# A change to a kernel

A Trainium2 kernel in raw Bass. Each change is traced through the code before it is run; then its result is given, and at the end why.

## The inputs

From the reference program:

~~~python
D_MODEL = 1024
BATCH = 1
SEQ = 256
DEPTH = 2
SC_WIDTH = D_MODEL // 2
SC_KERNEL = 3
MLA_HEADS = 8
MLA_NOPE = 64
MLA_ROPE = 32
MLA_V = 64
MLA_Q_RANK = 384
MLA_KV_RANK = 256
ROPE_BASE = 10000.0
Q_BLOCK = 128
IN_COLS = 3 * SC_WIDTH + MLA_Q_RANK + MLA_KV_RANK + MLA_ROPE
MIX_WIDTH = SC_WIDTH + MLA_HEADS * MLA_V
CONF_KERNEL = 31
CONF_WIDTH = D_MODEL
D_FF = 4 * D_MODEL
N_EVEN = (DEPTH + 1) // 2
N_ODD = DEPTH // 2
EPS = 1e-6
DEPTH_2 = 1
HEAD_DIM = 64
ROPE_THETA = 10000.0
NORM_EPS = 1e-6
NEG_INF = -1e30
DIFF_HEADS = 4
DIFF_V_DIM = 2 * HEAD_DIM
DIFF_WIDTH = DIFF_HEADS * DIFF_V_DIM
NSA_HEADS = 8
NSA_KV_GROUPS = 2
NSA_HEADS_PER_GROUP = NSA_HEADS // NSA_KV_GROUPS
NSA_WIDTH = NSA_HEADS * HEAD_DIM
KV_COLS = NSA_KV_GROUPS * HEAD_DIM
CMP_BLOCK = 32
CMP_STRIDE = 16
CMP_HIDDEN = 4 * HEAD_DIM
SLC_BLOCK = 64
SLC_TOPK = 16
WINDOW = 512
NSA_Q_BLOCK = 64
N_BRANCHES = 3
MIX_WIDTH_2 = DIFF_WIDTH + NSA_WIDTH
_drawn_inputs = setup_inputs
def setup_inputs(seed=0):
    out = dict(first_inputs(seed))
    for name, value in second_inputs(seed + 1).items():
        if name != "x":
            out[name + "_2"] = value
    return out
def setup_inputs(seed=0):
    import zlib
    import numpy as np
    out = dict(_drawn_inputs(seed))
    spreads = {}
    factors = {'even_q_norm': 8.0,
     'even_kv_norm': 7.534,
     'odd_b_pw1': 3.904,
     'odd_ln_b': 4.138,
     'lambda_q1_2': 200.0,
     'lambda_q2_2': 8.0,
     'lambda_k2_2': 8.0,
     'diff_subln_2': 3.244,
     'k_cmp_pos_2': 64.0,
     'v_cmp_pos_2': 4.585,
     'ffn_post_norm_2': 3.014,
     'lambda_k1_2': 8.0,
     'k_cmp_w1_2': 5.223,
     'k_cmp_w2_2': 5.025}
    for name, (base, spread) in spreads.items():
        noise = np.random.default_rng([zlib.crc32(name.encode()), seed]).standard_normal(out[name].shape)
        drawn = base * np.exp(spread * noise) if base else spread * noise
        out[name] = jnp.asarray(drawn.astype(out[name].dtype))
    for name, factor in factors.items():
        out[name] = (out[name] * factor).astype(out[name].dtype)
    return out
~~~

## The kernel

This version passes the check below. Parts that the changes do not touch are left out, as marked.

~~~python
from contextlib import ExitStack
import numpy as np
import concourse.bass as bass
from concourse import mybir
F32 = mybir.dt.float32
F32R = mybir.dt.float32r
BF16 = mybir.dt.bfloat16
I32 = mybir.dt.int32
ALU = mybir.AluOpType
ACT = mybir.ActivationFunctionType
AX = mybir.AxisListType.X
ds = bass.ds
P = 128
T = 256
M = T // P
D = 1024
KD = D // P
# ... lines 18 to 32 left out
HD = 64
DH = 4
LAM_INIT = 0.8 - 0.6 * float(np.exp(-0.3 * 0))
FF = 2816
FF_BLOCKS = FF // 256
PIECE = 2048
RING = 4
FF_RING = 3
C_ID, C_CAUSAL = 0, 128
# ... lines 42 to 45 left out
C_END = 632
# ... lines 47 to 52 left out
def shape_constants():
# ... lines 54 to 84 left out
    both = np.arange(FFT) < FFT - 2
    for i, (first, end) in enumerate(SPANS):
        at = tokens[i] - (first - CONV_PAD)
        inside = (at >= 0) & (at < FFT)
        c[:, C_FWD + i * P:C_FWD + (i + 1) * P] = np.where(inside[:, None], wave(is_sin, at), 0.0)
        at = tokens[i] - first
# ... lines 91 to 105 left out
FIRST = {}
_n = 0
for _name, _count in STAGES:
    FIRST[_name] = _n
# ... lines 110 to 115 left out
        self.eng, self.sem, self.count, self.turn, self.per = eng, sem, 0, None, 0
    def link(self, ins):
        self.count += 1
        ins.then_inc(self.sem, 1)
        self.eng.wait_ge(self.sem, self.count if self.turn is None else self.turn * self.per + self.count)
    def enter(self, turn, per):
        self.turn, self.per, self.at = turn, per, self.count
# ... lines 123 to 125 left out
        self.turn = None
def two_blocks(nc, a, out):
    with ExitStack() as ctx:
# ... lines 129 to 131 left out
        def S(name):
            if name not in sems:
                sems[name] = ctx.enter_context(nc.semaphore(name))
            return sems[name]
        raw = [sb(f"raw{i}", [P, PIECE]) for i in range(RING)]
        w_hi = [sb(f"w_hi{i}", [P, PIECE], F32R) for i in range(RING)]
        w_lo = [sb(f"w_lo{i}", [P, PIECE], F32R) for i in range(RING)]
        x = sb("x_res", [P, M, D])
        act_hl = sb("act_hl", [P, KD, 2 * T], F32R)
# ... lines 141 to 143 left out
        cst = sb("cst", [P, C_END])
# ... lines 145 to 148 left out
        ident = cst[:, C_ID:C_ID + P]
# ... lines 150 to 228 left out
        SCALE_LATER = (1, 3)
        junk = AR(0, M, D)
        gain_rows = AR(2048, P, p=KD)
        post_1, pre_1 = AR(4608, D), AR(7176, D)
        both_gains = (gain[0][:, :], AR(8200, D))
        gain_col = st[:, 176:176 + KD]
# ... lines 235 to 249 left out
        Z_GROUPS = ((0, 1), (1, 1), (2, 2), (4, 2), (6, 2))
# ... lines 251 to 262 left out
        ps = ctx.enter_context(nc.psum_tensor("ps", [P, 8, 512], F32))
        ACC, UP = 0, 4
# ... lines 265 to 268 left out
        def tall_out(bank, m, width=1024):
            return ps[:, bank + 2 * m:bank + 2 * m + 2, :].rearrange("p b n -> p (b n)")[:, 0:width]
        def turned(bank, k0, n):
            v = ps[:, bank:bank + 4, :].rearrange("p b (h t) -> p (b h) t", h=2)
            return v[:, k0:k0 + n, :]
        TILE_STEP = (4, 4)
        TILE_LOWS = sum(KD // n for n in TILE_STEP)
        def z_bank(k):
            return ps[:, UP + k % 4, T * (k // 4):T * (k // 4) + T]
        def turned_tile(bank, m, j):
# ... lines 279 to 284 stand in the diff
            return kcv[64 * par:64 * par + 64, :, part, 0:256]
        def turned_windows(par):
            return ps[64 * par:64 * par + 64, ACC + 2:ACC + 4, :].rearrange("p a (i q) -> p a i q", q=2)[:, :, :, par]
        pos_cols = col[:, 0, VC["kpos"]:VC["kpos"] + 32].rearrange("p (a j) -> p a j", a=2)
# ... lines 289 to 300 left out
        piece = {}
# ... lines 302 to 319 left out
        for c, (n0, n) in enumerate(W2C):
            for j in range(4):
                k0, kn, c0, cn = (4 * (j % 2), 4, n0 + 512 * (j // 2), 512) if c == 2 else (2 * j, 2, n0, n)
# ... lines 323 to 328 left out
        def back(n):
            return RING if n < FIRST["ffn"] + FF_RING else FF_RING
# ... lines 331 to 341 left out
        def pv(tile, n):
            k, w = piece[n][0:2]
            return tile[slot_of(n)][:, 0:k * w].rearrange("p (k n) -> p k n", k=k)
        with nc.Block() as block:
            @block.sync
            def _(sp):
                def load(n):
                    k, w, srcs = piece[n]
                    if n >= back(n):
                        sp.wait_ge(S("w_split"), n - back(n) + 1)
                    dst = pv(raw, n)
                    for i, src in enumerate(srcs):
                        part = w // len(srcs)
                        sp.dma_start(dst[:, :, i * part:(i + 1) * part], src).then_inc(S(f"landed{slot_of(n)}"), 16)
                def load_gain(s, src):
                    if s >= 4:
                        sp.wait_ge(S("gain_used"), max(s, 6) - 3)
                    sp.dma_start(gain[s % 4][:, :], src.partition_broadcast(P)).then_inc(S(f"gain{s % 4}"), 16)
# ... lines 360 to 371 stand in the diff
                    sp.dma_start(dst, src).then_inc(S(sem), 16)
                small(cst[:, P:C_END], a["shape_constants"][:, P:C_END])
                for name, src in (("ln_g", a["odd_ln_g"][0]), ("ln_b", a["odd_ln_b"][0])):
                    n = src.shape[0] // P
                    small(rows[VC[name]:VC[name] + n, 0, :], src.rearrange("(k p) -> k p", p=P), "rows_in")
                small(rows[VC["sc"]:VC["sc"] + 12, 0, :], a["even_sc_kernel"][0].rearrange("t (c p) -> (t c) p", p=P),
                      "rows_in")
                for name, src in (("kpos", a["k_cmp_pos_2"][0]), ("vpos", a["v_cmp_pos_2"][0])):
                    small(rows[VC[name]:VC[name] + 16, 0, :], src.rearrange("(j q) d -> j (q d)", q=2), "rows_in")
                sp.dma_start(posi[:, :], a["positions"][0].rearrange("(m p) -> p m", p=P),
                              allow_slow_non_contiguous=True).then_inc(S("small"), 16)
                sp.dma_start(subln, a["diff_subln_2"][0].rearrange("(p o) -> p o", o=1),
                              allow_slow_non_contiguous=True).then_inc(S("small"), 16)
# ... lines 385 to 399 left out
                def load_in_loop(n, i, per, src, cols=None):
                    slot = n % RING if per == 4 else (n - FIRST["ffn"]) % FF_RING
                    sp.wait_ge(S("w_split"), i * per + (n - (RING if per == 4 else FF_RING) + 1))
# ... lines 403 to 405 left out
                    sp.dma_start(dst, src).then_inc(S(f"landed{slot}"), 16)
                def load_conv():
# ... lines 408 to 414 left out
                    sp.wait_ge(S("bias_zero"), 1)
# ... lines 416 to 448 left out
                f0 = FIRST["ffn"]
# ... lines 450 to 457 left out
                sp.wait_ge(S("pe_piece"), f0)
                load_gain(11, gains[11])
                n = N_PIECES - 1
                sp.wait_ge(S("w_split"), n - FF_RING + 1)
                sp.dma_start(raw[slot_of(n)][:, :].rearrange("p (k n) -> p k n", k=2),
                             w_down[:, 2 * FF_BLOCKS - 2:2 * FF_BLOCKS, :]).then_inc(S(f"landed{slot_of(n)}"), 16)
                for m in range(M):
                    for h in range(2):
                        sp.wait_ge(S("x_new"), 4 * 5 + 2 * m + h + 1)
                        sp.dma_start(out[0, m * P:(m + 1) * P, 512 * h:512 * h + 512], x[:, m, 512 * h:512 * h + 512])\
                            .then_inc(S("stored"), 16)
                sp.wait_ge(S("stored"), 16 * 2 * M)
            @block.gpsimd
            def _(gp):
                me = Steps(gp, S("pool_step"))
                cursor = [0]
                def hi(n):
                    gp.wait_ge(S(f"landed{slot_of(n)}"), landed_at(n))
                    if n >= back(n):
                        gp.wait_ge(S("pe_piece"), n - back(n) + 1)
                    w = width_of(n)
                    gp.tensor_scalar(w_hi[slot_of(n)][:, 0:w], raw[slot_of(n)][:, 0:w], 1.0, 0.0,
                                     ALU.mult, ALU.add).then_inc(S("w_hi"), 1)
                def hi_until(n):
                    while cursor[0] <= min(n, N_PIECES - 1):
                        hi(cursor[0])
                        cursor[0] += 1
                def hi_in_loop(n, turn, per):
                    each = landed_at(n + per) - landed_at(n)
                    gp.wait_ge(S(f"landed{slot_of(n)}"), turn * each + landed_at(n))
                    gp.wait_ge(S("pe_piece"), turn * per + (n - back(n) + 1))
# ... lines 489 to 503 stand in the diff
                    gp.wait_ge(S("ssq"), squares[0])
                    h = sums[:, 2 * m:2 * m + 1]
                    me.link(gp.tensor_scalar(h, h, sums[:, 2 * m + 1:2 * m + 2], eps, ALU.add, ALU.add))
                    gp.tensor_tensor(dst[:, m:m + 1], h, mhalf[:, 0:1], ALU.pow).then_inc(S("rstd"), 1)
                def next_eps(m):
# ... lines 509 to 511 left out
                    me.link(gp.tensor_scalar(h, h, ssx[:, 2 * m + 1:2 * m + 2], EPS, ALU.add, ALU.add))
# ... lines 513 to 520 left out
                def boundary(s, last):
# ... lines 522 to 524 left out
                    if s in SCALE_LATER:
# ... lines 526 to 529 left out
                        gp.wait_ge(S("w_hi"), cursor[0])
# ... lines 531 to 534 left out
                    if s == 4:
                        cursor[0] = last + 3
                        gp.wait_ge(S("w_hi"), cursor[0])
# ... lines 538 to 540 left out
                    else:
                        hi_until(last + 2)
                        row_rsqrt(rs_post, ssh, 1, eps[1])
                        row_rsqrt(rs_pre, ssx, 1)
                        cursor[0] = min(last + 4, FIRST["ffn"] + 2) + 1
                        gp.wait_ge(S("w_hi"), cursor[0])
                def first_rsqrt(m):
                    gp.wait_ge(S("first_sq"), 2 * m + 2)
# ... lines 549 to 562 stand in the diff
                me.link(gp.tensor_tensor(ss4, ss4, eps4, ALU.add))
                gp.tensor_tensor(rs4, ss4, mhalf[:, 0:4], ALU.pow).then_inc(S("lat_rstd"), 1)
                gp.wait_ge(S("first_rows"), 1)
                for i, (gate, row) in enumerate(((gate_b, first_row), (gate_c, first_row_2))):
                    gp.wait_ge(S("wide_read"), 2 * i + 2)
# ... lines 568 to 571 left out
                def mlp(n0, s):
# ... lines 573 to 576 left out
                    gp.wait_ge(S("w_hi"), cursor[0])
# ... lines 578 to 583 left out
                gp.wait_ge(S("w_hi"), cursor[0])
                boundary(1, FIRST["mlp0"] - 1)
                mlp(FIRST["mlp0"], 0)
                gp.wait_ge(S("w_hi"), cursor[0])
# ... lines 588 to 620 left out
                me.link(gp.tensor_scalar(ss8, ss8, 1.0 / P, EPS, ALU.mult, ALU.add))
                me.link(gp.tensor_tensor(rs8, ss8, mhalf, ALU.pow))
                for i in range(8):
                    ins = gp.tensor_scalar(od[:, i, :], od[:, i, :], rs8[:, i:i + 1], None, ALU.mult)
                ins.then_inc(S("o_normed"), 1)
                cursor[0] = FIRST["w_out_2"] + 4
# ... lines 627 to 633 stand in the diff
                        each = 32 if (q - f0 - 2) % 3 < 2 else 16
                        gp.wait_ge(S(f"landed{slot_of(q)}"), i * each + base)
                        gp.wait_ge(S("pe_piece"), i * 3 + (q - FF_RING + 1))
                        gp.sem_inc(S("pool_turn"), 1)
                        gp.tensor_scalar(w_hi[slot_of(q)][:, :], raw[slot_of(q)][:, :], 1.0, 0.0,
                                         ALU.mult, ALU.add).then_inc(S("w_hi"), 1)
                cursor[0] = f0 + 3 * (FF_BLOCKS - 1)
                hi_until(N_PIECES)
# ... lines 642 to 644 left out
            def _(dve):
                me = Steps(dve, S("dve_step"))
                link = me.link
                tt, stt, tsc = dve.tensor_tensor, dve.scalar_tensor_tensor, dve.tensor_scalar
                cursor = [0]
                def lo(n, turn=0, per=0):
                    w = width_of(n)
                    dve.wait_ge(S("w_hi"), turn * per + n + 1)
                    tt(w_lo[slot_of(n)][:, 0:w], raw[slot_of(n)][:, 0:w],
                       w_hi[slot_of(n)][:, 0:w].bitcast(F32), ALU.subtract).then_inc(S("w_split"), 1)
# ... lines 655 to 658 left out
                def lo_half(n, half):
# ... lines 660 to 662 left out
                    dve.wait_ge(S("w_hi"), n + 1)
# ... lines 664 to 670 left out
                def piece_done(n, turn=0, per=0):
                    dve.wait_ge(S("pe_piece"), turn * per + n + 1)
                def act_lo(src, k0, n, count, scale=1.0):
                    dve.wait_ge(S("act_hi"), count)
                    dst, high = act_hl[:, k0:k0 + n, T:2 * T], act_hl[:, k0:k0 + n, 0:T].bitcast(F32)
                    if scale == 1.0:
                        tt(dst, src, high, ALU.subtract).then_inc(S("act_lo"), 1)
                    else:
                        stt(dst, src, scale, high, ALU.mult, ALU.subtract).then_inc(S("act_lo"), 1)
                norms, rsts, outs, ssqs = [0], [0], [0], [0]
                his = [0]
# ... lines 682 to 699 left out
                def pre_tile_1(g):
                    dve.wait_ge(S(f"gain{g % 4}"), 16 * (g // 4 + 1))
                    stt(pre_1, x[:, 1, :], rs_pre[:, 1:2], gain[g % 4][:, :], ALU.mult, ALU.mult).then_inc(S("pre_1"), 1)
# ... lines 703 to 709 left out
                def add_pre_half(s, h):
                    dve.wait_ge(S("gained_1"), 2 * SCALE_LATER.index(s) + h + 1)
# ... lines 712 to 740 left out
                def low_half(m, bank, k0):
                    n = TILE_STEP[m]
                    his[0] += 1
                    dve.wait_ge(S("act_hi"), his[0])
                    k = slice(k0, k0 + n)
                    tt(act_hl[:, k, T + m * P:T + (m + 1) * P], turned_part(bank, m, k0, n),
                       act_hl[:, k, m * P:(m + 1) * P].bitcast(F32), ALU.subtract).then_inc(S("act_lo"), 1)
# ... lines 748 to 750 left out
                def boundary_later(s, last):
                    g, at, base = norms[0], SCALE_LATER.index(s), ssqs[0]
# ... lines 753 to 757 left out
                    dve.wait_ge(S("ssq"), base + 3)
# ... lines 759 to 761 left out
                    dve.wait_ge(S("ssq"), base + 4)
# ... lines 763 to 797 left out
                def rope(dst, src, cos, sin, ta, tb, half):
                    idx = (slice(None),) * (len(dst.shape) - 1)
                    first, second = idx + (slice(0, half),), idx + (slice(half, 2 * half),)
# ... lines 801 to 803 left out
                    return tt(dst, ta, tb, ALU.add)
                def first_lo_half(n, j):
                    dve.wait_ge(S("w_hi" if j else "front_hi"), n + 1)
                    c = slice(1024 * j, 1024 * j + 1024)
                    ins = tt(w_lo[n][:, c], raw[n][:, c], w_hi[n][:, c].bitcast(F32), ALU.subtract)
# ... lines 809 to 831 stand in the diff
                dve.sem_inc(S("gain_used"), 1)
                lo_until(2)
                dve.wait_ge(S("cols"), 1)
                dve.tensor_copy(col[:, 0, 0:VROWS], ps[:, ACC + 3, 0:VROWS]).then_inc(S("cols_read"), 1)
# ... lines 836 to 844 left out
                dve.wait_ge(S("small"), 16 * 12)
# ... lines 846 to 849 left out
                for i, quarter in enumerate((0.25, 0.0)):
                    turns = rt[:, 2 + i:3 + i, 0:32].rearrange("p o (m f) -> p (o m) f", m=2)
# ... lines 852 to 891 left out
                for i, (k, n) in enumerate(((0, 2), (2, 2), (4, 1))):
                    dve.wait_ge(S("lat_hi"), i + 1)
                    tt(hl2[:, k:k + n, T:2 * T], turned(ACC, k, n), hl2[:, k:k + n, 0:T].bitcast(F32),
                       ALU.subtract).then_inc(S("lat_lo"), 1)
# ... lines 896 to 1061 left out
                def silu(g):
                    k0, kn = Z_GROUPS[g]
# ... lines 1064 to 1066 left out
                def z_low(g):
                    k0, kn = Z_GROUPS[g]
# ... lines 1069 to 1179 left out
                def compressed_shift():
# ... lines 1181 to 1189 left out
                    tt(pcv, pcv, cmx.unsqueeze(2).to_broadcast([P, 16, 15]), ALU.subtract).then_inc(S("cshift"), 1)
# ... lines 1191 to 1233 left out
                for j in range(2):
                    his[0] += 1
                    dve.wait_ge(S("act_hi"), his[0])
                    stt(act_hl[:, 2 * j:2 * j + 2, T:2 * T], turned(ACC + 2, 2 * j, 2), subln,
                        act_hl[:, 2 * j:2 * j + 2, 0:T].bitcast(F32), ALU.mult, ALU.subtract).then_inc(S("act_lo"), 1)
# ... lines 1239 to 1244 left out
                f0 = FIRST["ffn"]
# ... lines 1246 to 1280 left out
            @block.scalar
            def _(act):
                me = Steps(act, S("act_step"))
                link = me.link
# ... lines 1285 to 1291 stand in the diff
                his = [0]
                def piece_done(n, turn=0, per=0):
                    act.wait_ge(S("pe_piece"), turn * per + n + 1)
                def act_high(src, k0, n, scale=1.0):
                    f(act_hl[:, k0:k0 + n, 0:T], src, ACT.Copy, scale=scale).then_inc(S("act_hi"), 1)
# ... lines 1297 to 1303 stand in the diff
                squares = [0]
                def square(m, src, total, at=0):
                    squares[0] += 1
                    f(junk[:, m, at:at + src.shape[1]], src, ACT.Square, scale=1.0 / D ** 0.5, accum_out=total)\
# ... lines 1308 to 1321 left out
                def high_tile(m, bank):
                    n = TILE_STEP[m]
                    for k0 in range(0, KD, n):
                        turns[0] += 1
                        act.wait_ge(S("turned"), turns[0])
                        f(act_hl[:, k0:k0 + n, m * P:(m + 1) * P], turned_part(bank, m, k0, n), ACT.Copy)\
                            .then_inc(S("act_hi"), 1)
# ... lines 1329 to 1361 left out
                def high_of_turned(bank, pairs):
                    for j in range(pairs):
                        turns[0] += 1
                        act.wait_ge(S("turned"), turns[0])
                        act_high(turned(bank, 2 * j, 2), 2 * j, 2)
                def first_square(m):
                    act.wait_ge(S(f"x_in{m}"), 16)
                    for h in range(2):
# ... lines 1370 to 1386 stand in the diff
                    piece_done(W_IN_WIDE[b] + 1)
                    for j in range(2):
                        if b:
                            act.wait_ge(S("wide_read"), 2 * b - 1 + j)
                        f(ctmp[:, 2 * j:2 * j + 2, :], ps[:, UP + 2 * j:UP + 2 * j + 2, T:2 * T], ACT.Copy)\
# ... lines 1392 to 1405 left out
                for c0, c1, i in ((0, QR, 0), (QR, QR + KVR, 2)):
                    for m in range(M):
                        f(lat[:, m, c0:c1], ps[:, ACC + 2 * m + i // 2, 0:c1 - c0], ACT.Square,
                          scale=1.0 / (c1 - c0) ** 0.5, accum_out=ss4[:, i + m:i + m + 1]).then_inc(S("lat_ssq"), 1)
# ... lines 1410 to 1415 left out
                for i, (k, n) in enumerate(((0, 2), (2, 2), (4, 1))):
                    act.wait_ge(S("lat_turned"), i + 1)
                    f(hl2[:, k:k + n, 0:T], turned(ACC, k, n), ACT.Copy).then_inc(S("lat_hi"), 1)
# ... lines 1419 to 1423 left out
                for m in range(M):
                    src = tall_out(ACC, m, NH * QKD).rearrange("p (h d) -> p h d", h=NH)[:, :, 0:NOPE]
                    f(qf[:, m, :, 0:NOPE], src, ACT.Copy).then_inc(S("q_nope"), 1)
# ... lines 1427 to 1430 left out
                f(kf[:, 0, :, 0:NOPE], kv_0[:, :, 0:NOPE], ACT.Copy).then_inc(S("kv_0"), 1)
                def queries_copied(j):
                    act.wait_ge(S("q_turned"), j + 1)
                    f(qT[0:QKD, 2 * j:2 * j + 2, :], ps[0:QKD, ACC + j, :].rearrange("p (h t) -> p h t", h=2),
                      ACT.Copy, scale=float(QKD) ** -0.5).then_inc(S("qT"), 1)
                for j in range(3):
                    queries_copied(j)
                def pair_out(h, sem, bank, k0):
                    act.wait_ge(S(sem), h + 1)
                    act_high(ps[:, bank, 0:T].unsqueeze(1), k0, 1)
                def prob_turned(h):
                    act.wait_ge(S("probs_turned"), h + 1)
                    if h >= 4:
                        act.wait_ge(S("pv"), h // 2 - 1)
# ... lines 1445 to 1542 left out
                def z_tanh(g):
                    k0, kn = Z_GROUPS[g]
# ... lines 1545 to 1547 left out
                def z_high(g):
                    k0, kn = Z_GROUPS[g]
# ... lines 1550 to 1597 left out
                for j in range(4):
                    act.wait_ge(S("dqk_turned"), j + 1)
                    f(dqkT[:, 2 * j:2 * j + 2, :], ps[:, UP + j, :].rearrange("p (h t) -> p h t", h=2), ACT.Copy,
                      scale=HD ** -0.5 if j < 2 else 1.0).then_inc(S("dqkT"), 1)
                hi(n + 14)
                def hidden_out():
                    piece_done(FIRST["cmp"] + 3)
                    f(hpre, ps[0:67, ACC, :].rearrange("p (a n) -> p a n", a=2), ACT.Copy).then_inc(S("hpre"), 1)
                def queries_turned(swap):
                    for j in range(2):
                        act.wait_ge(S("nq_turned"), 2 * swap + j + 1)
                        f((nqT, nqT_swap)[swap][:, 2 * j:2 * j + 2, :], ps[:, ACC + 2 + j, :].rearrange("p (h t) -> p h t", h=2), ACT.Copy,
                          scale=HD ** -0.5).then_inc(S("nqT"), 1)
                def diff_out(u):
                    act.wait_ge(S("att_out"), u + 1)
                    scale = [rinv[u % 4][:, 2 * m:2 * m + 1] for m in range(M)]
# ... lines 1614 to 1631 left out
                def probs_turned(u):
# ... lines 1633 to 1637 left out
                    if u < DH:
                        f(pt2[u % 2][:, 0, :], ps[:, UP + 2, 0:384], ACT.Copy).then_inc(S("att_pT"), 1)
                    else:
                        f(pt2[(u - DH) % 4], ps[:, 4:6, 0:384], ACT.Copy).then_inc(S("att_pT"), 1)
# ... lines 1642 to 1653 left out
                f(hid_th, ps[:, ACC + 1, 0:120], ACT.Tanh, scale=0.5).then_inc(S("hid_tanh"), 1)
# ... lines 1655 to 1679 left out
                for j in range(2):
                    turns[0] += 1
                    act.wait_ge(S("turned"), turns[0])
# ... lines 1683 to 1691 left out
                f0 = FIRST["ffn"]
                def gate_half(i, turn):
                    for j in range(2):
# ... lines 1695 to 1700 left out
                        f(htmp[:, 2 * j:2 * j + 2, :], ps[:, UP + 2 * j:UP + 2 * j + 2, T:2 * T], ACT.Copy)\
                            .then_inc(S("ff_half"), 1)
                    act.wait_ge(S("ff_sum"), 2 * i + 1)
                    if turn is not None:
                        act.wait_ge(S("ff_hidden"), i)
                    f(esum, gsum, ACT.Tanh, scale=0.5).then_inc(S("ff_tanh"), 1)
                def ff_hi(i, dst=hl2):
# ... lines 1708 to 1714 stand in the diff
                    ff_hi(i + 1)
                gate_half(FF_BLOCKS - 1, FF_BLOCKS - 2)
                ff_hi(FF_BLOCKS - 1, act_hl)
                for m in range(M):
# ... lines 1719 to 1721 left out
            def _(pe):
                def mm(o, l, r, start, stop):
                    return pe.matmul(o, l, r, start=start, stop=stop, skip_group_check=True)
                def turn(o, src):
                    return pe.transpose(o, src, ident[0:src.shape[0], 0:src.shape[0]])
                def keep_warm(bank, n):
                    for _ in range(n):
                        mm(ps[:, bank, :], mask_id[:, :], mask_neg[:, :].unsqueeze(1).to_broadcast([P, 4, P]), True, True)
                def arrived(n, turn_=0, per=0):
                    pe.wait_ge(S("w_split"), turn_ * per + n + 1)
                def pv_hl(tile, n):
                    return tile[slot_of(n)][:, :].rearrange("p (k n) -> p k n", k=4)
                def piece_of(tile, n):
                    return tile[slot_of(n)][:, :].rearrange("p (k n) -> p k n", k=8)
                def wide(n, bank, lhs_k0, moving, first, last, k, cols, turn_=0, per=0, read=None, out=False):
                    wh = w_hi[slot_of(n)][:, 0:k * cols].rearrange("p (k n) -> p k n", k=k)
                    wl = w_lo[slot_of(n)][:, 0:k * cols].rearrange("p (k n) -> p k n", k=k)
                    width = moving.shape[2]
                    for c0 in range(0, cols // P, 2):
                        if read:
                            pe.wait_ge(S(read[0]), read[1 + c0 // 2])
                        for part in range(2):
                            if c0 == 0:
                                pe.wait_ge(S("w_hi" if part == 0 else "w_split"), turn_ * per + n + 1)
# ... lines 1746 to 1756 left out
                    ins.then_inc(S("pe_piece"), 1)
                def tall(n, bank, lhs, lhs_k0, first, last, k, cols, turn_=0, per=0, tiles=range(M), free=True, half=None, apart=2, split=512, low_last=False, k_waits=None):
                    if low_last:
                        pe.wait_ge(S("w_hi"), n + 1)
                    else:
                        arrived(n, turn_, per)
                    wh = w_hi[slot_of(n)][:, 0:k * cols].rearrange("p (k n) -> p k n", k=k)
                    wl = w_lo[slot_of(n)][:, 0:k * cols].rearrange("p (k n) -> p k n", k=k)
                    for parts in ((0, 2), (1,)) if low_last else ((0, 1, 2),):
                        if parts == (1,):
                            arrived(n, turn_, per)
                        for kk in range(k):
                            if k_waits:
                                need_lows(k_waits[kk])
# ... lines 1771 to 1781 left out
                    if free:
                        ins.then_inc(S("pe_piece"), 1)
# ... lines 1784 to 1798 left out
                normed, lows = [0], [0]
                def turn_half(bank, m, j):
# ... lines 1801 to 1804 left out
                    ins.then_inc(S("turned"), 1)
# ... lines 1806 to 1810 left out
                def by_tile(v, m):
                    return v.rearrange("p (a t) -> p a t", a=2)[:, :, m * P:(m + 1) * P]
                def wide_by_tile(n, turn_bank, out=False, halves_between=False):
                    def low_part(piece_, toks, cs):
                        h, wl = piece_ - n, pv_hl(w_lo, piece_)
# ... lines 1816 to 1820 left out
                    for m in range(M):
# ... lines 1822 to 1826 left out
                        for h in range(2):
                            pe.wait_ge(S("w_hi"), n + h + 1)
                            wh = pv_hl(w_hi, n + h)
# ... lines 1830 to 1838 left out
                    for c in range(4):
                        low_part(n, slice(0, T), (c,))
                        ins = low_part(n + 1, slice(0, T), (c,))
                        if c == 3:
                            ins.then_inc(S("pe_piece"), 2)
                        if out and c == 1:
                            ins.then_inc(S("front_out"), 1)
                def turn_normed():
                    for k in range(KD):
                        for m in range(M):
# ... lines 1849 to 1856 left out
                            if m == 1 and k in (4, 6):
                                for b in (range(3) if k == 4 else (3,)):
                                    mm(ps[:, ACC + b, :], sel[:, b % 2, :], bias_pw2, True, False)
                            if m == 0 and k >= 4:
                                pe.wait_ge(S("z_odd" if k % 2 else "z"), k // 2 - 1)
                            ins = turn(z_bank(k)[:, m * P:(m + 1) * P], nrm[:, m, k * P:(k + 1) * P])
                        ins.then_inc(S("z_turned"), 1)
                    normed[0] += 2
# ... lines 1865 to 1904 stand in the diff
                    if j == 1:
                        pe.wait_ge(S("rstd"), 2)
                        for m in range(M):
                            mm(ps[:, ACC + 2 * m + 1, 320:320 + P], rs_pre[:, m:m + 1].to_broadcast([P, P]), ident,
                               False, True)
                for b in (1, 2):
                    for h in range(2):
                        wide(W_IN_WIDE[b] + h, UP, 4 * h, act_hl, h == 0, h == 1, 4, 512,
# ... lines 1913 to 1962 left out
                def probs_times_v(p):
# ... lines 1964 to 1973 left out
                    ins.then_inc(S("pv"), 1)
# ... lines 1975 to 2005 left out
                tall_by_tile(FIRST["w_out"] + 1, [(act_hl, 2), (act_hl, 4), (act_hl, 6)],
                             waits=[("act_lo", lows[0] + 4), None, ("act_lo", lows[0] + 6)], turn_bank=TURN_BANK[1])
# ... lines 2008 to 2040 left out
                def pw_part(n, h, m, bank, parts, by_lows=False, first=False):
                    wh, wl = pv_hl(w_hi, n), pv_hl(w_lo, n)
# ... lines 2043 to 2386 left out
                f0 = FIRST["ffn"]
# ... lines 2388 to 2427 left out
~~~

## The check

Each version is built for the chip and then run in the instruction-level simulator with its race detector on. The run must end, and the outputs must be finite and agree with the reference within bounds. A version can fail by a data race, a semaphore race, a deadlock, NaN or inf, wrong values, a read of memory that it has not written, or a refusal by the build. The simulator fills memory that was never written with NaN and refuses most reads of bytes that still belong to an earlier tile.

## Change 1, to the kernel above

~~~diff
--- before.py
+++ after.py
@@ -279,6 +279,11 @@
             return ps[:, bank + 2 * m + j, :].rearrange("p (k t) -> p k t", k=4)
         def turned_part(bank, m, k0, n):
             return turned_tile(bank, m, k0 // 4)[:, k0 % 4:k0 % 4 + n, :]
+        FIRST_STEPS = ((0, 0, 2), (0, 2, 2), (1, 0, 4), (0, 4, 4), (1, 4, 2), (1, 6, 2))
+        FIRST_TURNS = (0, 1, 3, 2, 4, 5)
+        def first_turned(m, k):
+            bank, at = ((k // 2, k % 2), (2, k % 4))[k // 4] if m == 0 else ((3, k), (k // 2 % 2, 2 + k % 2))[k // 4]
+            return ps[:, ACC + bank, at * P:(at + 1) * P]
         def score_bank(u):
             return UP if u < DH else ACC + 2 - 2 * (u % 2)
         def kcv_of(par, part):
@@ -360,12 +365,17 @@
                 gains = [a["sandwich_gains"][i, j, :] for i in range(2) for j in range(4)] + [
                     a["attn_pre_norm_2"][0, :], a["attn_post_norm_2"][0, :],
                     a["ffn_pre_norm_2"][0, :], a["ffn_post_norm_2"][0, :]]
-                for m in range(M):
+                def load_x(m):
                     sp.dma_start(x[:, m, :], a["x"][0, m * P:(m + 1) * P, :]).then_inc(S(f"x_in{m}"), 16)
-                for n in range(2):
-                    for j in range(2):
-                        sp.dma_start(pv(raw, n)[:, 2 * j:2 * j + 2, :], piece[n][2][0][:, 2 * j:2 * j + 2, :])\
-                            .then_inc(S(f"landed{n}" if j else f"front_landed{n}"), 16)
+                def load_half(n, j):
+                    sp.dma_start(pv(raw, n)[:, 2 * j:2 * j + 2, :], piece[n][2][0][:, 2 * j:2 * j + 2, :])\
+                        .then_inc(S(f"landed{n}" if j else f"front_landed{n}"), 16)
+                load_x(0)
+                load_half(0, 0)
+                load_x(1)
+                load_half(0, 1)
+                for j in range(2):
+                    load_half(1, j)
                 for n in range(2, 4):
                     load(n)
                 def small(dst, src, sem="small"):
@@ -489,15 +499,17 @@
                     gp.sem_inc(S("pool_turn"), 1)
                     gp.tensor_scalar(w_hi[slot_of(n)][:, :], raw[slot_of(n)][:, :], 1.0, 0.0,
                                      ALU.mult, ALU.add).then_inc(S("w_hi"), 1)
-                def hi_half(n, j):
-                    gp.wait_ge(S(f"landed{n}" if j else f"front_landed{n}"), 16)
+                def first_piece_half(j):
+                    gp.wait_ge(S("landed0" if j else "front_landed0"), 16)
                     c = slice(1024 * j, 1024 * j + 1024)
-                    ins = gp.tensor_scalar(w_hi[n][:, c], raw[n][:, c], 1.0, 0.0, ALU.mult, ALU.add)
+                    ins = gp.tensor_scalar(w_hi[0][:, c], raw[0][:, c], 1.0, 0.0, ALU.mult, ALU.add)
                     ins.then_inc(S("w_hi" if j else "front_hi"), 1)
-                    cursor[0] = n + 1
                 gp.memset(mask_id[:, :], 0.0)
                 gp.memset(mask_neg[:, :], 0.0).then_inc(S("blank"), 1)
                 me.link(gp.memset(mhalf, -0.5))
+                me.link(gp.memset(ident, 0.0))
+                gp.affine_select(out=ident, in_=ident, pattern=[[-1, P]], compare_op=ALU.not_equal, fill=1.0, base=0,
+                                 channel_multiplier=1).then_inc(S("identity"), 1)
                 squares = [0]
                 def row_rsqrt(dst, sums, m, eps=EPS):
                     squares[0] += 2
@@ -549,14 +561,14 @@
                     h = ssx[:, 2 * m:2 * m + 1]
                     me.link(gp.tensor_scalar(h, h, ssx[:, 2 * m + 1:2 * m + 2], EPS, ALU.add, ALU.add))
                     gp.tensor_tensor(rs_pre[:, m:m + 1], h, mhalf[:, 0:1], ALU.pow).then_inc(S("rstd"), 1)
-                for n in range(2):
-                    for j in range(2):
-                        hi_half(n, j)
-                hi_until(3)
+                for j in range(2):
+                    first_piece_half(j)
                 for m in range(M):
                     first_rsqrt(m)
                 means = ssx.rearrange("p (m h) -> p m h", m=M)[:, :, 0].unsqueeze(1).to_broadcast([P, 2, M])
                 me.link(gp.tensor_scalar(eps4.rearrange("p (a m) -> p a m", a=2), means, EPS, None, ALU.mult))
+                cursor[0] = FIRST["w_in_tall"] + 2
+                gp.wait_ge(S("w_hi"), cursor[0])
                 hi_until(FIRST["w_in_tall"] + 2)
                 cursor[0] = FIRST["mlp0"]
                 gp.wait_ge(S("lat_ssq"), 4)
@@ -627,7 +639,8 @@
                 gp.wait_ge(S("w_hi"), cursor[0])
                 f0 = FIRST["ffn"]
                 boundary(5, f0 - 1)
-                with gp.Fori(0, FF_BLOCKS - 2) as i:
+                gp.wait_ge(S("w_hi"), f0 + 6)
+                with gp.Fori(1, FF_BLOCKS - 2) as i:
                     for j in range(3):
                         q = f0 + 3 + j
                         base = landed_at(q)
@@ -809,23 +822,23 @@
                     if j:
                         ins.then_inc(S("w_split"), 1)
                     cursor[0] = n + 1
-                def first_low(m, k0):
+                def first_low(i):
+                    m, k0, n = FIRST_STEPS[i]
                     his[0] += 1
                     dve.wait_ge(S("act_hi"), his[0])
-                    for k in range(k0, k0 + TILE_STEP[m]):
-                        ins = stt(act_hl[:, k, T + m * P:T + (m + 1) * P], turned_part(ACC, m, k, 1)[:, 0, :],
-                                  gain_col[:, k:k + 1], act_hl[:, k, m * P:(m + 1) * P].bitcast(F32),
-                                  ALU.mult, ALU.subtract)
+                    for k in range(k0, k0 + n):
+                        ins = stt(act_hl[:, k, T + m * P:T + (m + 1) * P], first_turned(m, k), gain_col[:, k:k + 1],
+                                  act_hl[:, k, m * P:(m + 1) * P].bitcast(F32), ALU.mult, ALU.subtract)
                     ins.then_inc(S("act_lo"), 1)
                 dve.wait_ge(S("gain_turned"), 1)
                 dve.tensor_copy(gain_col, ps[:, UP + 2, 0:KD]).then_inc(S("gain_col"), 1)
                 dve.wait_ge(S("gain_col"), 1)
-                for m in range(M):
-                    first_low(m, 0)
+                for i in range(3):
+                    first_low(i)
                 first_lo_half(0, 0)
                 first_lo_half(0, 1)
-                for m in range(M):
-                    first_low(m, 4)
+                for i in range(3, 6):
+                    first_low(i)
                 first_lo_half(1, 0)
                 first_lo_half(1, 1)
                 norms[0] = 1
@@ -1285,7 +1298,6 @@
                 f = act.activation
                 def small(dst, src, sem="small"):
                     act.dma_start(dst, src).then_inc(S(sem), 16)
-                small(cst[:, 0:P], a["shape_constants"][:, 0:P], "cst_in")
                 small(gain_rows, a["sandwich_gains"][0, 0, :].rearrange("(k p) -> k p", p=P), "gain0")
                 act.wait_ge(S("pool_step"), 1)
                 f(st[:, 171:172], mhalf[:, 0:1], ACT.Square)
@@ -1297,7 +1309,8 @@
                 turns, outs = [0], [0]
                 def hi(n):
                     act.wait_ge(S(f"landed{slot_of(n)}"), landed_at(n))
-                    act.wait_ge(S("pe_piece"), n - back(n) + 1)
+                    if n >= back(n):
+                        act.wait_ge(S("pe_piece"), n - back(n) + 1)
                     act.wait_ge(S("w_hi"), n)
                     w = width_of(n)
                     f(w_hi[slot_of(n)][:, 0:w], raw[slot_of(n)][:, 0:w], ACT.Copy).then_inc(S("w_hi"), 1)
@@ -1370,17 +1383,25 @@
                         c = slice(512 * h, 512 * h + 512)
                         f(junk[:, m, c], x[:, m, c], ACT.Square, scale=1.0 / D ** 0.5,
                           accum_out=ssx[:, 2 * m + h:2 * m + h + 1]).then_inc(S("first_sq"), 1)
-                def first_high(m, k0):
-                    act.wait_ge(S("turned"), 2 * m + k0 // 4 + 1)
-                    for k in range(k0, k0 + 4):
-                        ins = f(act_hl[:, k, m * P:(m + 1) * P], turned_part(ACC, m, k, 1)[:, 0, :], ACT.Copy,
-                                scale=gain_col[:, k:k + 1])
+                def first_high(i):
+                    m, k0, n = FIRST_STEPS[i]
+                    act.wait_ge(S("turned"), FIRST_TURNS.index(i) + 1)
+                    for k in range(k0, k0 + n):
+                        ins = f(act_hl[:, k, m * P:(m + 1) * P], first_turned(m, k), ACT.Copy, scale=gain_col[:, k:k + 1])
                     ins.then_inc(S("act_hi"), 1)
+                def second_piece_half(j):
+                    act.wait_ge(S("landed1" if j else "front_landed1"), 16)
+                    act.wait_ge(S("w_hi" if j else "front_hi"), 1)
+                    c = slice(1024 * j, 1024 * j + 1024)
+                    f(w_hi[1][:, c], raw[1][:, c], ACT.Copy).then_inc(S("w_hi" if j else "front_hi"), 1)
                 act.wait_ge(S("gain_col"), 1)
-                for k0 in (0, 4):
-                    for m in range(M):
-                        first_high(m, k0)
-                turns[0] = 4
+                for i in range(len(FIRST_STEPS)):
+                    first_high(i)
+                turns[0] = len(FIRST_STEPS)
+                second_piece_half(0)
+                second_piece_half(1)
+                hi(2)
+                hi(3)
                 for m in range(M):
                     first_square(m)
                 def wide_half(b):
@@ -1708,7 +1729,10 @@
                     act.wait_ge(S("ff_hidden"), i + 1)
                     f(dst[:, 0:2, 0:T], hb[:, 0:2, :], ACT.Copy, scale=0.5).then_inc(S("ff_hi"), 1)
                 gate_half(0, None)
+                hi(f0 + 3)
                 ff_hi(0)
+                hi(f0 + 4)
+                hi(f0 + 5)
                 with act.Fori(0, FF_BLOCKS - 2) as i:
                     gate_half(i + 1, i)
                     piece_done(f0 + 4, i, 3)
@@ -1865,40 +1889,57 @@
                 def need_lows(n):
                     pe.wait_ge(S("act_lo"), n)
                 pe.wait_ge(S("blank"), 1)
-                keep_warm(UP + 3, 10)
-                pe.wait_ge(S("cst_in"), 16)
-                pe.wait_ge(S("gain0"), 16)
-                turn(ps[:, UP + 2, 0:KD], gain_rows).then_inc(S("gain_turned"), 1)
-                for m in range(M):
+                def turn_x(i):
+                    m, k0, n = FIRST_STEPS[i]
                     pe.wait_ge(S(f"x_in{m}"), 16)
-                    for k in range(KD):
-                        ins = turn(turned_tile(ACC, m, k // 4)[:, k % 4, :], x[:, m, k * P:(k + 1) * P])
-                        if k % 4 == 3:
-                            ins.then_inc(S("turned"), 1)
-                    keep_warm(UP + 3, 3)
+                    for k in range(k0, k0 + n):
+                        ins = turn(first_turned(m, k), x[:, m, k * P:(k + 1) * P])
+                    ins.then_inc(S("turned"), 1)
                 def turn_rows():
                     pe.wait_ge(S("rows_in"), 16 * 5)
                     turn(ps[:, ACC + 3, 0:VROWS], rows[0:VROWS, 0, :]).then_inc(S("cols"), 1)
                 n = W_IN_WIDE[0]
-                for h in range(2):
-                    wh, wl = pv_hl(w_hi, n + h), pv_hl(w_lo, n + h)
-                    for kk in range(4):
-                        k = 4 * h + kk
-                        pe.wait_ge(S("front_hi" if kk < 2 else "w_hi"), h + 1)
-                        for m in range(M):
-                            need_lows(lows[0] + 2 * h + m + 1)
-                            for c in range(4):
-                                mm(by_tile(ps[:, UP + c, :], m), wh[:, kk, c * P:(c + 1) * P],
-                                   by_tile(act_hl[:, k, :], m), m == 0 and k == 0, False)
-                    if h == 1:
-                        turn_rows()
+                def first_highs(h, kk, m):
+                    wh, k = pv_hl(w_hi, n + h), 4 * h + kk
+                    pe.wait_ge(S("front_hi" if kk < 2 else "w_hi"), h + 1)
+                    need_lows(next(i + 1 for i, (m_, k0, n_) in enumerate(FIRST_STEPS) if m_ == m and k0 <= k < k0 + n_))
+                    for c in range(4):
+                        mm(by_tile(ps[:, UP + c, :], m), wh[:, kk, c * P:(c + 1) * P],
+                           by_tile(act_hl[:, k, :], m), m == 0 and k == 0, False)
+                def first_lows(h):
+                    wl = pv_hl(w_lo, n + h)
                     arrived(n + h)
                     for c in range(4):
                         for kk in range(4):
                             ins = mm(ps[:, UP + c, 0:T], wl[:, kk, c * P:(c + 1) * P], act_hl[:, 4 * h + kk, 0:T],
                                      False, h == 1 and kk == 3)
                     ins.then_inc(S("pe_piece"), 1)
-                lows[0] += TILE_LOWS
+                keep_warm(UP + 3, 8)
+                pe.wait_ge(S("identity"), 1)
+                turn_x(0)
+                turn_x(1)
+                pe.wait_ge(S("gain0"), 16)
+                turn(ps[:, UP + 2, 0:KD], gain_rows).then_inc(S("gain_turned"), 1)
+                turn_x(3)
+                keep_warm(UP + 3, 3)
+                turn_x(2)
+                first_highs(0, 0, 0)
+                first_highs(0, 1, 0)
+                need_lows(2)
+                turn_x(4)
+                turn_x(5)
+                first_highs(0, 0, 1)
+                first_highs(0, 1, 1)
+                for kk in (2, 3):
+                    for m in range(M):
+                        first_highs(0, kk, m)
+                first_lows(0)
+                for kk in range(4):
+                    for m in range(M):
+                        first_highs(1, kk, m)
+                turn_rows()
+                first_lows(1)
+                lows[0] += len(FIRST_STEPS)
                 pe.wait_ge(S("cols_read"), 1)
                 for j, (k, kn) in enumerate(TALL_K):
                     tall(FIRST["w_in_tall"] + j, ACC, act_hl, k, j == 0, j == 2, kn, A_COLS, split=QR)
~~~

### Trace

1. Hunks in order.
- Adds `FIRST_STEPS`, `FIRST_TURNS` and `first_turned(m, k)`, a new map of x transposes into PSUM banks ACC+0 to ACC+3.
- SP: interleaves x and the halves of pieces 0 and 1; same semaphores `x_in0/1`, `front_landed0/1`, `landed0/1`.
- Pool start: rounds only piece 0; builds `ident` by `memset` and `affine_select`, raising `identity`; `pool_step` gains one.
- Pool: drops rounding of pieces 1 to 3, sets `cursor[0]`, waits on `w_hi`.
- Pool FFN: waits `w_hi >= f0 + 6`, loop starts at 1.
- DVE: `first_low` takes a step; six steps.
- ACT: drops the `cst_in` DMA; `hi` guards its `pe_piece` wait; six `first_high`, then piece 1 halves, `hi(2)`, `hi(3)`; later `hi(f0+3..5)`.
- PE: new start order, six `turned` increments, `lows` moves by 6.

2. The bank map by hand. m=0: k=0,1 give `(k // 2, k % 2)` = bank 0, columns 0 and 1; k=2,3 bank 1, columns 0 and 1; k=4..7 bank 2. m=1: k=0..3 bank 3; k=4,5 give `(k // 2 % 2, 2 + k % 2)` = bank 0, columns 2 and 3; k=6,7 bank 1, columns 2 and 3. So 16 distinct slots of 128 fp32, and no overlap. `at` never exceeds 3, so 512 columns suffice.

3. Numbering. PE transposes steps 0, 1, 3, 2, 4, 5, each raising `turned`. ACT waits `FIRST_TURNS.index(i) + 1`: i=0:1, 1:2, 2:4, 3:3, 4:5, 5:6. At step 2 the wait for 4 covers step 3 too, so step 3's wait of 3 is already met. DVE waits `act_hi` 1 to 6 in step order, which is ACT's order, and raises `act_lo` 1 to 6. `turns[0]` becomes 6 and `lows[0]` 6, matching the signals. `norms` and `his` follow likewise.

4. Can two engines meet in one PSUM bank? The Trainium skill's PSUM page says any two engines on one bank and quadrant collide, readers included. Steps 0 to 3 are in banks 0, 1, 3, 2: PE writes one bank while ACT reads another and DVE a third. Within a step DVE waits for `act_hi`, raised by the last copy of that step. Banks 0 and 1 are reused by steps 4 and 5. PE executes `need_lows(2)` before `turn_x(4)`; `act_lo` 2 comes after DVE's reads of step 1, and those after ACT's. Then step 4 is read by ACT in bank 0 while PE writes bank 1: separate. `turn_rows` writes bank 3 after `first_highs(1, 3, 1)`, which needs `act_lo` 6; step 2 was read by 3. Closed.

5. The UP banks. `gain_turned` writes bank 6 and DVE copies it before raising `gain_col`. PE's first matmul into bank 6 needs `act_lo` 1, which DVE raises after that copy. `keep_warm(UP + 3, 3)` touches only bank 7, on PE itself.

6. Accumulation bits with m=0 going ahead of m=1. `first_highs(0, 0, 0)` has start true on banks 4 to 7 and clears each bank's bits. `first_highs(0, 1, 0)` adds into m=0 columns. `first_highs(0, 0, 1)` has start false and meets clear bits on m=1 columns, so it overwrites. No later start in those banks during the group; the transposes go to ACC banks. Each of k=0..7 is multiplied once for each m, and `first_lows` adds the low part over both tiles. The sums are those of before.

7. Operand waits in `first_highs`: k=0,m=1 gives step 2, wait 3; k=2,m=0 gives 2; k=4,m=0 gives 4; k=4,m=1 gives 5; k=6,m=1 gives 6. Right in each case. The name `n` inside is `W_IN_WIDE[0]`, and the generator uses `n_`, so it is not captured.

8. `ident`: who writes it before the first read? `me.link(gp.memset(ident, 0.0))` waits for completion, then `affine_select` keeps elements where p - j != 0 and fills 1.0 on the diagonal. PE waits `identity` before `turn_x(0)`. SP's remaining DMA covers `cst[:, P:C_END]`, disjoint. The `small` count is unaffected, since the removed load used `cst_in`. The one printed wait on `cst_in` is removed too; a further one in left-out lines cannot be seen. ACT's `pool_step` wait of 1 is still met by the mhalf memset alone.

9. `w_hi` with two writers. Pool raises `front_hi` to 1 and `w_hi` to 1. ACT's `second_piece_half` waits for 1 on each before raising to 2. `hi(2)` waits `w_hi >= 2`, `hi(3)` waits 3, and their `pe_piece` waits are skipped as n < RING. So values 1 to 4 have one fixed order. Each wait for `n + 1` names one increment.

10. Pool then waits `w_hi >= FIRST["w_in_tall"] + 2`. `STAGES` is left out. PE uses pieces wide 0 (two), then three tall ones, which puts `w_in_tall` at 2 and the wait at 4, equal to ACT's last. Piece 4 is then Pool's by `hi_until(4)`. Could a circle arise? ACT reaches `hi(3)` after six `first_high`, which need PE transposes; those need `act_lo` 2; DVE raises that before waiting for any weight. DVE's step 3 sits behind `first_lo_half(0, 1)`, which needs only Pool's piece 0, which waits only on DMA. Then `first_square` feeds `first_rsqrt`, and PE's `rstd` wait at j == 1 follows. No circle.

11. FFN hand-over. Pool's old turn 0 did q = f0+3, f0+4, f0+5 with waits `base` and `pe_piece` f0+1, f0+2, f0+3. ACT's `hi` waits `landed_at(n)` and `n - 3 + 1`, the same values. Its wait `w_hi >= n` orders the increments f0+4 to f0+6. Pool waits f0+6; turn 1 does f0+6 to f0+8, a middle turn 4 f0+15 to f0+17, turn 8 f0+27 to f0+29, and `cursor[0] = f0 + 30` follows. No piece is missed or doubled, taking `Fori`'s second argument as an end, which that cursor requires.

12. Does ACT stall itself there? `hi(f0+5)` needs PE done with f0+2 and SP's load, which needs `w_split` f0+3. Neither seems to need `gate_half(1)`: f0+2 is the first piece of block 1, and `gate_half(0)` has already read the UP banks. `hi(f0+3)` precedes `ff_hi(0)` and needs piece f0 finished. The DVE and PE orders there (lines 1246 to 1280, 2388 onward) are left out, so this leg rests on the printed half.

13. `pool_turn` gets three fewer increments. No printed line waits on it.

14. Weighing. No fault was found in the banks, counts or bits. The riskiest new access is `turn_x(4)` into bank 0, still possibly being read; `need_lows(2)` closes it. Residual risks are a hidden wait on `cst_in` or `pool_turn`, and ACT blocking in the FFN start. The forecast is a pass.

Verdict before the run: it passes the check (chance of passing: 85 in 100).

### Result

The version passed the check. It also gave the right result on a Trainium2 chip.

## Why change 1 passed

A near version failed with a data race:

~~~text
PsumBankConflict: PSUM bank conflict (core 0): DVE READ(ps) and the earlier Activation READ(ps) both use PSUM bank 0, partitions 0-31, and nothing orders them: the earlier instruction is Activation instruction #6 and engine DVE is only synchronized with Activation instructions through #4.
Prior Instruction I-1946 : ACT Activation out=[dt.float32r@act_hl_set+1536:[[4096, 128], [1, 128]]] in=[dt.float32@ps_set+384:[[4096, 128], [1, 128]], 0, dt.float32@st_set+179:[[192, 128], [1, 1]], 0] func=ActivationFunctionType.Copy  update:S[act_hi]++1
[cut]
~~~

From that version to this one (the hunks that bear on the fault; 2 others are left out):

~~~diff
--- before.py
+++ after.py
@@ -280,4 +280,9 @@
         def turned_part(bank, m, k0, n):
             return turned_tile(bank, m, k0 // 4)[:, k0 % 4:k0 % 4 + n, :]
+        FIRST_STEPS = ((0, 0, 2), (0, 2, 2), (1, 0, 4), (0, 4, 4), (1, 4, 2), (1, 6, 2))
+        FIRST_TURNS = (0, 1, 3, 2, 4, 5)
+        def first_turned(m, k):
+            bank, at = ((k // 2, k % 2), (2, k % 4))[k // 4] if m == 0 else ((3, k), (k // 2 % 2, 2 + k % 2))[k // 4]
+            return ps[:, ACC + bank, at * P:(at + 1) * P]
         def score_bank(u):
             return UP if u < DH else ACC + 2 - 2 * (u % 2)
@@ -818,23 +823,21 @@
                         ins.then_inc(S("w_split"), 1)
                     cursor[0] = n + 1
-                def first_low(m, k0):
-                    for k in range(k0, k0 + 4):
-                        if k % 2 == 0:
-                            his[0] += 1
-                            dve.wait_ge(S("act_hi"), his[0])
-                        ins = stt(act_hl[:, k, T + m * P:T + (m + 1) * P], turned_part(ACC, m, k, 1)[:, 0, :],
-                                  gain_col[:, k:k + 1], act_hl[:, k, m * P:(m + 1) * P].bitcast(F32),
-                                  ALU.mult, ALU.subtract)
-                        if k % 2:
-                            ins.then_inc(S("act_lo"), 1)
+                def first_low(i):
+                    m, k0, n = FIRST_STEPS[i]
+                    his[0] += 1
+                    dve.wait_ge(S("act_hi"), his[0])
+                    for k in range(k0, k0 + n):
+                        ins = stt(act_hl[:, k, T + m * P:T + (m + 1) * P], first_turned(m, k), gain_col[:, k:k + 1],
+                                  act_hl[:, k, m * P:(m + 1) * P].bitcast(F32), ALU.mult, ALU.subtract)
+                    ins.then_inc(S("act_lo"), 1)
                 dve.wait_ge(S("gain_turned"), 1)
                 dve.tensor_copy(gain_col, ps[:, UP + 2, 0:KD]).then_inc(S("gain_col"), 1)
                 dve.wait_ge(S("gain_col"), 1)
-                for m in range(M):
-                    first_low(m, 0)
+                for i in range(3):
+                    first_low(i)
                 first_lo_half(0, 0)
                 first_lo_half(0, 1)
-                for m in range(M):
-                    first_low(m, 4)
+                for i in range(3, 6):
+                    first_low(i)
                 first_lo_half(1, 0)
                 first_lo_half(1, 1)
@@ -1381,11 +1384,10 @@
                         f(junk[:, m, c], x[:, m, c], ACT.Square, scale=1.0 / D ** 0.5,
                           accum_out=ssx[:, 2 * m + h:2 * m + h + 1]).then_inc(S("first_sq"), 1)
-                def first_high(m, k0):
-                    act.wait_ge(S("turned"), 2 * m + k0 // 4 + 1)
-                    for k in range(k0, k0 + 4):
-                        ins = f(act_hl[:, k, m * P:(m + 1) * P], turned_part(ACC, m, k, 1)[:, 0, :], ACT.Copy,
-                                scale=gain_col[:, k:k + 1])
-                        if k % 2:
-                            ins.then_inc(S("act_hi"), 1)
+                def first_high(i):
+                    m, k0, n = FIRST_STEPS[i]
+                    act.wait_ge(S("turned"), FIRST_TURNS.index(i) + 1)
+                    for k in range(k0, k0 + n):
+                        ins = f(act_hl[:, k, m * P:(m + 1) * P], first_turned(m, k), ACT.Copy, scale=gain_col[:, k:k + 1])
+                    ins.then_inc(S("act_hi"), 1)
                 def second_piece_half(j):
                     act.wait_ge(S("landed1" if j else "front_landed1"), 16)
@@ -1394,8 +1396,7 @@
                     f(w_hi[1][:, c], raw[1][:, c], ACT.Copy).then_inc(S("w_hi" if j else "front_hi"), 1)
                 act.wait_ge(S("gain_col"), 1)
-                for k0 in (0, 4):
-                    for m in range(M):
-                        first_high(m, k0)
-                turns[0] = 4
+                for i in range(len(FIRST_STEPS)):
+                    first_high(i)
+                turns[0] = len(FIRST_STEPS)
                 second_piece_half(0)
                 second_piece_half(1)
@@ -1889,8 +1890,9 @@
                     pe.wait_ge(S("act_lo"), n)
                 pe.wait_ge(S("blank"), 1)
-                def turn_x(m, j):
+                def turn_x(i):
+                    m, k0, n = FIRST_STEPS[i]
                     pe.wait_ge(S(f"x_in{m}"), 16)
-                    for k in range(4 * j, 4 * j + 4):
-                        ins = turn(turned_tile(ACC, m, j)[:, k % 4, :], x[:, m, k * P:(k + 1) * P])
+                    for k in range(k0, k0 + n):
+                        ins = turn(first_turned(m, k), x[:, m, k * P:(k + 1) * P])
                     ins.then_inc(S("turned"), 1)
                 def turn_rows():
@@ -1915,13 +1917,16 @@
                 keep_warm(UP + 3, 8)
                 pe.wait_ge(S("identity"), 1)
-                turn_x(0, 0)
+                turn_x(0)
+                turn_x(1)
                 pe.wait_ge(S("gain0"), 16)
                 turn(ps[:, UP + 2, 0:KD], gain_rows).then_inc(S("gain_turned"), 1)
-                turn_x(0, 1)
+                turn_x(3)
                 keep_warm(UP + 3, 3)
-                turn_x(1, 0)
+                turn_x(2)
                 first_highs(0, 0, 0)
                 first_highs(0, 1, 0)
-                turn_x(1, 1)
+                need_lows(2)
+                turn_x(4)
+                turn_x(5)
                 first_highs(0, 0, 1)
                 first_highs(0, 1, 1)
~~~

The riskiest place was the PSUM bank that ScalarE reads to make the high part and VectorE reads again for the low part. The skill's PSUM page says two engines on one bank and quadrant collide, two reads included; the message enforces the same.

In the near version one ScalarE call copied four slots of one bank but raised `act_hi` at every odd `k`: `if k % 2:` `ins.then_inc(S("act_hi"), 1)`. VectorE, after the first increment, could read slots 0 and 1 of bank 0 while ScalarE was still on slots 2 and 3. The message shows this: Activation instruction #6 reads `ps_set+384`, slot 3 of bank 0, and VectorE is synchronized only through #4.

Here a step's `act_hi` comes once, after its last copy, and no two consecutive steps share a bank: the steps go 0, 1, 3, 2, 0, 1. When VectorE reads bank 0 for step 0, ScalarE may be at step 1 in bank 1 or beyond. Its return to bank 0 is step 4, which needs the fifth `turned`; TensorE raises that only after `need_lows(2)`, so VectorE has finished steps 0 and 1 by then. The same line keeps TensorE's writes of `turn_x(4)` and `turn_x(5)` off banks still being read.

The trace in hindsight. Step 4 decided it: one `act_hi` per step, distinct banks, and `need_lows(2)` before banks 0 and 1 are reused.

Step 2's "no overlap" and steps 3, 5, 6 and 7 recount correctly. Step 11 recounts too: turn 8 ends at f0+29, and `FF_BLOCKS` is 11, so `cursor[0]` becomes f0+30.

Step 10 rested on left-out `STAGES` for the value 4; step 8 on no unseen `cst_in` wait; step 12 on unseen VectorE and TensorE order; step 13 on no unseen `pool_turn` wait. The pass settles these doubts for the simulator, and the right result on the chip agrees. Step 14's remaining risks did not occur.

To carry over. When a change re-splits PSUM tiles that one engine reads after another, check that the signal comes after the first engine's last access to that bank, and that a bank's reuse waits for the later reader; disjoint columns do not help.
